# Row-wise cosine similarity of two 8192 by 8192 float32 matrices

A Trainium2 kernel in Tile, and a series of changes to it. Each change is traced through the code, then its result is given.

Thirty groups of 256 rows stream through three SBUF slots, with x and y loads alternating on the SP queue; the last four batches of 128 rows arrive in column pieces. TensorE turns each landed slot into one increment of `for_act` and one of `for_dve`; ScalarE then squares and sums each row, and VectorE forms the x·y dots, keeping part of x in the PSUM tile `side`. Semaphores for squared and used data tell SP when a slot may be overwritten. In the batches, the `Queue` objects count completions on each engine, and `parts` columns are reduced into `bsum` for batch 2 and into `base` for batch 3. Norms, the added 1e-8 and reciprocals follow, and transposes through PSUM lay the results out for two stores.

## The reference

~~~python
import numpy as np
def setup_inputs():
    return {
        "x": np.random.randn(8192, 8192).astype(np.float32),
        "y": np.random.randn(8192, 8192).astype(np.float32),
    }
def reference(x: np.ndarray, y: np.ndarray) -> np.ndarray:
    x_norm = np.linalg.norm(x, axis=1, keepdims=True)
    y_norm = np.linalg.norm(y, axis=1, keepdims=True)
    return np.sum(x * y, axis=1) / (x_norm.squeeze() * y_norm.squeeze() + 1e-8)
import numpy as _np_drawn
_drawn = setup_inputs
def setup_inputs():
    _np_drawn.random.seed(166764961)
    return _drawn()
~~~

## The kernel

This version passes the check below.

~~~python
from contextlib import ExitStack
import concourse.bass as bass
import concourse.tile as tile
from concourse import bass_utils, mybir
from concourse._compat import with_exitstack
FP32 = mybir.dt.float32
U8 = mybir.dt.uint8
ALU = mybir.AluOpType
ACTF = mybir.ActivationFunctionType
AX = mybir.AxisListType
EPS = 1e-8
XX, YY, XY = 0, 1, 2
DVE = mybir.EngineType.DVE
def first_load_and_last_wait(nc):
    blocks = nc.m.functions[0].blocks
    body = next(b for b in blocks if any(i.opcode == "DMACopy" for i in b.instructions))
    load = next(i for i in body.instructions if i.opcode == "DMACopy")
    assert not load.sync_info.on_wait
    opening = blocks[0]
    head = list(opening.instructions)
    at = 1 + next(n for n, i in enumerate(head)
                  if i.opcode == "ISA" and i.engine == load.engine)
    body.instructions = [i for i in body.instructions if i.name != load.name]
    opening.instructions = head[:at] + [load] + head[at:]
    closing = blocks[-1]
    for b in blocks:
        waits = [i for i in b.instructions
                 if i.sync_info and any(
                     "stored" in (w.ant_name or "") for w in i.sync_info.on_wait)]
        if waits:
            b.instructions = [i for i in b.instructions if i.name not in {w.name for w in waits}]
            closing.instructions = waits + list(closing.instructions)
class Queue:
    def __init__(self, engine, sem):
        self.engine, self.sem, self.count, self.seen = engine, sem, 0, {}
    def wait(self, *marks):
        need = {}
        for sem, n in marks:
            if self.seen.get(id(sem), 0) < n:
                need[id(sem)] = (sem, max(n, need.get(id(sem), (sem, 0))[1]))
        for key, (sem, n) in need.items():
            self.engine.wait_ge(sem, n)
            self.seen[key] = n
    def done(self, ins):
        ins.then_inc(self.sem, 1)
        self.count += 1
        return self.sem, self.count
@with_exitstack
def kernel_body(
    ctx: ExitStack,
    tc: tile.TileContext,
    x: bass.AP,
    y: bass.AP,
    out: bass.AP,
):
    nc = tc.nc
    nc.at_finalize(first_load_and_last_wait)
    P = nc.NUM_PARTITIONS
    n_rows, K = x.shape
    nt = n_rows // P
    NB, SLOTS = 4, 3
    G = (nt - NB) // 2
    R = G // SLOTS
    SIDE, BANK, VJUNK = 4096, 512, 3072
    CUT = 2 * K - SIDE
    xg = x[0:G * 2 * P, :].rearrange("(r a p j) k -> r a p (j k)", a=SLOTS, p=P, j=2)
    yg = y[0:G * 2 * P, :].rearrange("(r a p j) k -> r a p (j k)", a=SLOTS, p=P, j=2)
    xv = x.rearrange("(t p) k -> t p k", p=P)
    yv = y.rearrange("(t p) k -> t p k", p=P)
    PIECES = [
        [("x", 8192, "A"), ("y", 8192, "A")],
        [("x", 8192, "A"), ("y", 8192, "A")],
        [("x", 8192, "A"), ("y", 4736, "A"), ("y", 3456, "A")],
        [("x", 3968, "A"), ("y", 3200, "A"), ("x", 2176, "A"), ("y", 640, "V"),
         ("y", 1024, "A"), ("y", 1280, "A"), ("x", 896, "A"), ("y", 896, "A"),
         ("x", 768, "A"), ("y", 384, "A"), ("y", 384, "A"), ("x", 384, "V"),
         ("y", 384, "A")],
    ]
    sb = ctx.enter_context(tc.tile_pool(name="sb", bufs=1))
    ps = ctx.enter_context(tc.tile_pool(name="ps", bufs=1, space=bass.MemoryType.PSUM))
    slots = [sb.tile([P, 2 * K], FP32, name=f"slot{s}") for s in range(SLOTS)]
    side = ps.tile([P, SIDE], FP32, name="side")
    junk = sb.tile([P, K], U8, name="junk")
    vjunk = sb.tile([P, VJUNK], U8, name="vjunk")
    gsum = sb.tile([P, 3, R, 2 * SLOTS], FP32, name="gsum")
    gnorm = sb.tile([P, 2, 2 * G], FP32, name="gnorm")
    gden = sb.tile([P, 2 * G], FP32, name="gden")
    part = sb.tile([P, 1], FP32, name="part")
    bsum = sb.tile([P, 3, NB], FP32, name="bsum")
    bnorm = sb.tile([P, 2, NB], FP32, name="bnorm")
    bden = sb.tile([P, NB], FP32, name="bden")
    base = sb.tile([P, 3], FP32, name="base")
    fin = sb.tile([P, 1], FP32, name="fin")
    ident = sb.tile([P, P], FP32, name="ident")
    dummy = sb.tile([P, 1], FP32, name="dummy")
    orow = sb.tile([G, P, 2], FP32, name="orow")
    dots = sb.tile([NB, P], FP32, name="dots")
    orl = sb.tile([NB, P], FP32, name="orl")
    def sem(name):
        return tc.alloc_semaphore(name)
    landed = [sem(f"landed{s}") for s in range(SLOTS)]
    for_act, for_dve = sem("for_act"), sem("for_dve")
    squared, x_squared, y_squared, partial, x_used, y_used = (
        sem(n) for n in ("squared", "x_squared", "y_squared", "partial", "x_used", "y_used"))
    act, dve, pe, pool = (
        Queue(e, sem(n)) for e, n in (
            (nc.scalar, "act"), (nc.vector, "dve"), (nc.tensor, "pe"), (nc.gpsimd, "pool")))
    sp = Queue(nc.sync, None)
    def take(engine, s, n=1):
        engine.wait_ge(s, n).then_inc(s, -n)
    def square(src, acc, into=junk):
        return nc.scalar.activation(out=into, in_=src, func=ACTF.Square, accum_out=acc)
    def dot(a, b, acc, into, init=0.0):
        return nc.vector.tensor_tensor_reduce(
            out=into, in0=a, in1=b, scale=1.0, scalar=init, op0=ALU.mult, op1=ALU.add,
            accum_out=acc)
    def load(src, m):
        return nc.sync.dma_start(out=slots[m % SLOTS], in_=src).then_inc(landed[m % SLOTS], 16)
    class Piece:
        def __init__(self, b, n):
            self.which, self.w, self.engine = PIECES[b][n]
            before = [q for q in PIECES[b][:n] if q[0] == self.which]
            self.i, a = len(before), sum(q[1] for q in before)
            half = slots[b % SLOTS]
            xs, ys = half[:, a:a + self.w], half[:, K + a:K + a + self.w]
            self.x, self.src = xs, xs if self.which == "x" else ys
            self.dram = (xv if self.which == "x" else yv)[nt - NB + b, :, a:a + self.w]
            self.mark = (sem(f"piece{b}_{n}"), 16)
            self.over = []
    pieces = [[Piece(b, n) for n in range(len(PIECES[b]))] for b in range(NB)]
    with tc.tile_critical():
        load(xg[0, 0], 0)
        load(yg[0, 0], 1)
        load(xg[0, 1], 2)
        with nc.sync.Fori(0, R - 1) as r:
            for m in range(SLOTS, 3 * SLOTS):
                g, src = m // 2, (yg if m % 2 else xg)
                if (m - SLOTS) % 2:
                    take(nc.sync, y_squared)
                    take(nc.sync, y_used)
                else:
                    take(nc.sync, x_used)
                load(src[r + g // SLOTS, g % SLOTS], m)
        for m in range(2 * G - 3, 2 * G):
            if (m - SLOTS) % 2:
                take(nc.sync, y_squared)
                take(nc.sync, y_used)
            else:
                take(nc.sync, x_used)
            g, src = m // 2, (yg if m % 2 else xg)
            load(src[g // SLOTS, g % SLOTS], m)
        with nc.tensor.Fori(0, R):
            for m in range(2 * SLOTS):
                take(nc.tensor, landed[m % SLOTS], 16)
                nc.tensor.sem_inc(for_act, 1)
                nc.tensor.sem_inc(for_dve, 1)
        act.done(nc.scalar.memzero(dummy))
        act.wait((act.sem, 1))
        act.done(nc.scalar.sqrt(out=dummy, in_=dummy))
        with nc.scalar.Fori(0, R) as r:
            for m in range(2 * SLOTS):
                s, q, c = slots[m % SLOTS], (YY if m % 2 else XX), m // 2 * 2
                take(nc.scalar, for_act)
                for j in range(2):
                    square(s[:, j * K:(j + 1) * K], gsum[:, q, r, c + j:c + j + 1]).then_inc(
                        squared, 1)
                    take(nc.scalar, squared)
                nc.scalar.sem_inc(y_squared if m % 2 else x_squared, 1)
        with nc.Fori(0, R, engines=(DVE,), head_slot={DVE: 80}) as r:
            for a in range(SLOTS):
                xt, yt, c = slots[2 * a % SLOTS], slots[(2 * a + 1) % SLOTS], 2 * a
                take(nc.vector, for_dve)
                nc.vector.tensor_copy(out=side, in_=xt[:, CUT:])
                take(nc.vector, for_dve)
                take(nc.vector, x_squared)
                dot(xt[:, K:CUT], yt[:, K:CUT], part, xt[:, K:CUT]).then_inc(partial, 1)
                dot(xt[:, 0:K], yt[:, 0:K], gsum[:, XY, r, c:c + 1], xt[:, 0:K]).then_inc(
                    x_used, 1)
                take(nc.vector, partial)
                dot(side, yt[:, CUT:], gsum[:, XY, r, c + 1:c + 2], side, part).then_inc(
                    partial, 1)
                take(nc.vector, partial)
                nc.vector.sem_inc(y_used, 1)
        pool.done(nc.gpsimd.memset(ident, 0.0))
        pool.wait((pool.sem, 1))
        identity = pool.done(nc.gpsimd.affine_select(
            out=ident, in_=ident, compare_op=ALU.not_equal, fill=1.0, base=0,
            pattern=[[-1, P]], channel_multiplier=1))
        class Ring:
            def __init__(self, tile_, queue):
                self.tile, self.queue, self.at, self.live = tile_, queue, 0, []
            def room(self, w):
                if self.at + w > self.tile.shape[-1]:
                    self.at = 0
                a, self.at = self.at, self.at + w
                old = [k for k in self.live if k[0] < a + w and k[1] > a]
                self.live = [k for k in self.live if k not in old] + [(a, a + w, None)]
                self.queue.wait(*[k[2] for k in old])
                return self.tile[:, a:a + w]
            def done(self, ins):
                a, b, _ = self.live.pop()
                mark = self.queue.done(ins)
                self.live.append((a, b, mark))
                return mark
        manys = {}
        for b in range(NB):
            ny = sum(1 for q in pieces[b] if q.which == "y")
            if ny > 1:
                m = max(len(pieces[b]) - ny, ny - 1 if b == NB - 1 else ny)
                parts = sb.tile([P, 3, m], FP32, name=f"parts{b}")
                manys[b] = parts, pool.done(nc.gpsimd.memset(parts, 0.0))
        ring = {"A": Ring(junk, act), "V": Ring(vjunk, dve)}
        def reciprocal(norm, den, squared, dotted):
            dve.wait(squared, dotted)
            m = dve.done(nc.vector.tensor_mul(out=den, in0=norm[:, 0], in1=norm[:, 1]))
            dve.wait(m)
            m = dve.done(nc.vector.tensor_scalar_add(out=den, in0=den, scalar1=EPS))
            dve.wait(m)
            return dve.done(nc.vector.reciprocal(out=den, in_=den))
        def flat(t):
            return t.rearrange("p q r c -> p q (r c)")
        def take_slot(b):
            m = 2 * G - SLOTS + b
            if b < SLOTS:
                if m % 2:
                    take(nc.sync, y_squared)
                    take(nc.sync, y_used)
                else:
                    take(nc.sync, x_used)
            else:
                sp.wait(*freed[b - SLOTS])
        freed = {}
        stores = []
        last = NB - 1
        for b in range(NB):
            parts, m_zero = bsum[:, :, b:b + 1], None
            if b in manys:
                parts, m_zero = manys[b]
            take_slot(b)
            for p in pieces[b]:
                nc.sync.dma_start(out=p.src, in_=p.dram).then_inc(p.mark[0], 16)
            marks = []
            xmarks = []
            for n, p in enumerate(pieces[b]):
                chained = b == last and n == len(pieces[b]) - 1
                if not chained:
                    acc = parts[:, XX if p.which == "x" else YY, p.i:p.i + 1]
                    xy, init = parts[:, XY, p.i:p.i + 1], 0.0
                else:
                    dve.wait(*marks)
                    m_base = dve.done(nc.vector.tensor_reduce(
                        out=base, in_=parts, axis=AX.X, op=ALU.add))
                    acc, xy, init = fin, bsum[:, XY, b:b + 1], base[:, XY:XY + 1]
                zero = [m_zero] if m_zero else []
                if p.engine == "A":
                    act.wait(p.mark, *zero)
                    mk = ring["A"].done(square(p.src, acc, ring["A"].room(p.w)))
                else:
                    dve.wait(p.mark, *zero)
                    mk = ring["V"].done(dot(p.src, p.src, acc, ring["V"].room(p.w)))
                marks.append(mk)
                if p.which == "x":
                    xmarks.append((p.mark, mk))
                else:
                    over = p.w > VJUNK
                    dve.wait(p.mark, *zero, *[q[0] for q in xmarks],
                             *([q[1] for q in xmarks] if over else []),
                             *([m_base] if chained else []))
                    if over:
                        mk_dot = dve.done(dot(p.x, p.src, xy, p.x, init))
                    else:
                        mk_dot = ring["V"].done(
                            dot(p.x, p.src, xy, ring["V"].room(p.w), init))
                    marks.append(mk_dot)
                if chained:
                    m_fin, m_dot = mk, marks[-1]
                if b == last and n == 4:
                    act.wait(m_sum)
                    m_norm = act.done(nc.scalar.activation(
                        out=bnorm[:, :, 0:last], in_=bsum[:, 0:2, 0:last], func=ACTF.Sqrt))
                    m_den = reciprocal(bnorm[:, :, 0:last], bden[:, 0:last], m_norm, m_sum)
            if b in manys and b != last:
                dve.wait(*marks)
                m_sum = dve.done(nc.vector.tensor_reduce(
                    out=bsum[:, :, b:b + 1], in_=parts, axis=AX.X, op=ALU.add))
            freed[b] = marks
            if b == 0:
                act.wait(*[k for k in marks if k[0] is act.sem])
                m_norm = act.done(nc.scalar.activation(
                    out=gnorm, in_=flat(gsum)[:, 0:2], func=ACTF.Sqrt))
                m_g = reciprocal(gnorm, gden, m_norm, marks[-1])
                dve.wait(m_g)
                m_g = dve.done(nc.vector.tensor_mul(
                    out=gden, in0=flat(gsum)[:, XY], in1=gden))
                rows = []
                for j in range(2):
                    t = side[0:G, j * BANK:j * BANK + P]
                    pe.wait(identity, m_g)
                    mk = pe.done(nc.tensor.transpose(
                        out=t, in_=gden[:, j:2 * G:2], identity=ident))
                    dve.wait(mk)
                    rows.append(dve.done(nc.vector.tensor_copy(out=orow[:, :, j], in_=t)))
                stored = (sem("stored_groups"), 16)
            if b == 2:
                sp.wait(*rows)
                nc.sync.dma_start(
                    out=out[0:G * 2 * P].rearrange("(g q) -> g q", q=2 * P),
                    in_=orow.rearrange("g p j -> g (p j)")).then_inc(stored[0], 16)
        psl = [side[0:NB, j * BANK:j * BANK + P] for j in range(2, 4)]
        act.wait(m_base)
        m_xn = act.done(nc.scalar.activation(
            out=bnorm[:, 0, last:], in_=base[:, XX:XX + 1], func=ACTF.Sqrt))
        act.wait(m_fin)
        m_yn = act.done(nc.scalar.activation(
            out=bnorm[:, 1, last:], in_=fin, func=ACTF.Sqrt, bias=base[:, YY:YY + 1]))
        pe.wait(identity, m_dot)
        m_xy = pe.done(nc.tensor.transpose(out=psl[0], in_=bsum[:, XY, :], identity=ident))
        act.wait(m_xy)
        m_dots = act.done(nc.scalar.copy(out=dots, in_=psl[0]))
        dve.wait(m_xn, m_yn)
        mk = dve.done(nc.vector.tensor_scalar(
            out=bden[:, last:], in0=bnorm[:, 1, last:], scalar1=bnorm[:, 0, last:],
            scalar2=EPS, op0=ALU.mult, op1=ALU.add))
        dve.wait(mk)
        mk = dve.done(nc.vector.reciprocal(out=bden[:, last:], in_=bden[:, last:]))
        pe.wait(m_den, mk)
        mk = pe.done(nc.tensor.transpose(out=psl[1], in_=bden, identity=ident))
        dve.wait(mk, m_dots)
        mk = dve.done(nc.vector.tensor_mul(out=orl, in0=psl[1], in1=dots))
        sp.wait(mk)
        stored_last = (sem("stored_last"), 16)
        nc.sync.dma_start(
            out=out.rearrange("(t p) -> t p", p=P)[nt - NB:, :], in_=orl).then_inc(
                stored_last[0], 16)
        sp.wait(stored, stored_last)
_INS = ['x', 'y']
_OUTS = [((8192,), 'float32')]
def kernel(**inputs):
    import numpy as _np
    import concourse.bacc as _bacc
    import concourse.tile as _tile
    from concourse import mybir as _mybir
    from concourse.bass_utils import run_bass_kernel_spmd as _run
    nc = _bacc.Bacc("TRN2", target_bir_lowering=False, num_devices=1)
    arrays, args = {}, []
    for name in _INS:
        a = _np.ascontiguousarray(inputs[name])
        if a.dtype.kind in "iu":
            a = a.astype(_np.int64)
        arrays[f"in_{name}_dram"] = a
        args.append(nc.dram_tensor(f"in_{name}_dram", a.shape, _mybir.dt.from_np(a.dtype), kind="ExternalInput").ap())
    for i, (shape, dtype) in enumerate(_OUTS):
        dt = _mybir.dt.from_np(_np.dtype(dtype))
        args.append(nc.dram_tensor(f"out_{i}_dram", shape, dt, kind="ExternalOutput").ap())
    with _tile.TileContext(nc) as tc:
        kernel_body(tc, *args)
    r = _run(nc, [arrays], core_ids=[0])
    got = tuple(r.results[0][f"out_{i}_dram"] for i in range(len(_OUTS)))
    return got[0]
~~~

## The check

Each version is built for the chip and then run in the instruction-level simulator with its race detector on. The run must end, and the outputs must be finite and agree with the reference within bounds. A version can fail by a data race (a PSUM bank conflict among them), a semaphore race, a deadlock, NaN or inf, wrong values, a read of memory that it has not written, or a refusal by the build. The simulator fills memory that was never written with NaN and refuses most reads of bytes that still belong to an earlier tile. Tile gives a tile its slot at its first write; tiles of one tag take their slots in the order in which the code first writes them, while other ready work may be reordered; a deadlock over slots is found when the kernel is built.

## Change 1, to the kernel above

~~~diff
--- before.py
+++ after.py
@@ -10,18 +10,17 @@
 AX = mybir.AxisListType
 EPS = 1e-8
 XX, YY, XY = 0, 1, 2
-DVE = mybir.EngineType.DVE
 def first_load_and_last_wait(nc):
     blocks = nc.m.functions[0].blocks
     body = next(b for b in blocks if any(i.opcode == "DMACopy" for i in b.instructions))
-    load = next(i for i in body.instructions if i.opcode == "DMACopy")
-    assert not load.sync_info.on_wait
+    loads = [i for i in body.instructions if i.opcode == "DMACopy"][:4]
+    assert not any(i.sync_info.on_wait for i in loads)
     opening = blocks[0]
     head = list(opening.instructions)
     at = 1 + next(n for n, i in enumerate(head)
-                  if i.opcode == "ISA" and i.engine == load.engine)
-    body.instructions = [i for i in body.instructions if i.name != load.name]
-    opening.instructions = head[:at] + [load] + head[at:]
+                  if i.opcode == "ISA" and i.engine == loads[0].engine)
+    body.instructions = [i for i in body.instructions if i.name not in {k.name for k in loads}]
+    opening.instructions = head[:at] + loads + head[at:]
     closing = blocks[-1]
     for b in blocks:
         waits = [i for i in b.instructions
@@ -98,10 +97,11 @@
     orl = sb.tile([NB, P], FP32, name="orl")
     def sem(name):
         return tc.alloc_semaphore(name)
+    first = sem("first")
     landed = [sem(f"landed{s}") for s in range(SLOTS)]
     for_act, for_dve = sem("for_act"), sem("for_dve")
-    squared, x_squared, y_squared, partial, x_used, y_used = (
-        sem(n) for n in ("squared", "x_squared", "y_squared", "partial", "x_used", "y_used"))
+    squared, x_squared, y_squared, partial, used = (
+        sem(n) for n in ("squared", "x_squared", "y_squared", "partial", "used"))
     act, dve, pe, pool = (
         Queue(e, sem(n)) for e, n in (
             (nc.scalar, "act"), (nc.vector, "dve"), (nc.tensor, "pe"), (nc.gpsimd, "pool")))
@@ -116,6 +116,7 @@
             accum_out=acc)
     def load(src, m):
         return nc.sync.dma_start(out=slots[m % SLOTS], in_=src).then_inc(landed[m % SLOTS], 16)
+    again = [*landed, for_act, for_dve, squared, x_squared, y_squared, partial]
     class Piece:
         def __init__(self, b, n):
             self.which, self.w, self.engine = PIECES[b][n]
@@ -125,38 +126,34 @@
             xs, ys = half[:, a:a + self.w], half[:, K + a:K + a + self.w]
             self.x, self.src = xs, xs if self.which == "x" else ys
             self.dram = (xv if self.which == "x" else yv)[nt - NB + b, :, a:a + self.w]
-            self.mark = (sem(f"piece{b}_{n}"), 16)
-            self.over = []
+            self.mark = (again.pop() if again and b == NB - 1 else sem(f"piece{b}_{n}"), 16)
     pieces = [[Piece(b, n) for n in range(len(PIECES[b]))] for b in range(NB)]
     with tc.tile_critical():
-        load(xg[0, 0], 0)
+        for start, step in ((0, 8), (4, 8), (2, 4), (1, 2)):
+            nc.sync.dma_start(
+                out=slots[0][start::step], in_=xg[0, 0, start::step]).then_inc(
+                    landed[0] if step == 2 else first, 16)
         load(yg[0, 0], 1)
         load(xg[0, 1], 2)
         with nc.sync.Fori(0, R - 1) as r:
             for m in range(SLOTS, 3 * SLOTS):
                 g, src = m // 2, (yg if m % 2 else xg)
-                if (m - SLOTS) % 2:
-                    take(nc.sync, y_squared)
-                    take(nc.sync, y_used)
-                else:
-                    take(nc.sync, x_used)
+                take(nc.sync, used)
                 load(src[r + g // SLOTS, g % SLOTS], m)
         for m in range(2 * G - 3, 2 * G):
-            if (m - SLOTS) % 2:
-                take(nc.sync, y_squared)
-                take(nc.sync, y_used)
-            else:
-                take(nc.sync, x_used)
+            sp.wait((used, m - 2 * G + SLOTS + 1))
             g, src = m // 2, (yg if m % 2 else xg)
             load(src[g // SLOTS, g % SLOTS], m)
+        nc.tensor.wait_ge(first, 48)
         with nc.tensor.Fori(0, R):
             for m in range(2 * SLOTS):
                 take(nc.tensor, landed[m % SLOTS], 16)
                 nc.tensor.sem_inc(for_act, 1)
                 nc.tensor.sem_inc(for_dve, 1)
-        act.done(nc.scalar.memzero(dummy))
-        act.wait((act.sem, 1))
-        act.done(nc.scalar.sqrt(out=dummy, in_=dummy))
+        nc.scalar.memzero(dummy).then_inc(squared, 1)
+        take(nc.scalar, squared)
+        nc.scalar.sqrt(out=dummy, in_=dummy).then_inc(squared, 1)
+        take(nc.scalar, squared)
         with nc.scalar.Fori(0, R) as r:
             for m in range(2 * SLOTS):
                 s, q, c = slots[m % SLOTS], (YY if m % 2 else XX), m // 2 * 2
@@ -166,7 +163,7 @@
                         squared, 1)
                     take(nc.scalar, squared)
                 nc.scalar.sem_inc(y_squared if m % 2 else x_squared, 1)
-        with nc.Fori(0, R, engines=(DVE,), head_slot={DVE: 80}) as r:
+        with nc.vector.Fori(0, R) as r:
             for a in range(SLOTS):
                 xt, yt, c = slots[2 * a % SLOTS], slots[(2 * a + 1) % SLOTS], 2 * a
                 take(nc.vector, for_dve)
@@ -175,12 +172,13 @@
                 take(nc.vector, x_squared)
                 dot(xt[:, K:CUT], yt[:, K:CUT], part, xt[:, K:CUT]).then_inc(partial, 1)
                 dot(xt[:, 0:K], yt[:, 0:K], gsum[:, XY, r, c:c + 1], xt[:, 0:K]).then_inc(
-                    x_used, 1)
+                    used, 1)
                 take(nc.vector, partial)
                 dot(side, yt[:, CUT:], gsum[:, XY, r, c + 1:c + 2], side, part).then_inc(
                     partial, 1)
                 take(nc.vector, partial)
-                nc.vector.sem_inc(y_used, 1)
+                take(nc.vector, y_squared)
+                nc.vector.sem_inc(used, 1)
         pool.done(nc.gpsimd.memset(ident, 0.0))
         pool.wait((pool.sem, 1))
         identity = pool.done(nc.gpsimd.affine_select(
@@ -220,13 +218,8 @@
         def flat(t):
             return t.rearrange("p q r c -> p q (r c)")
         def take_slot(b):
-            m = 2 * G - SLOTS + b
             if b < SLOTS:
-                if m % 2:
-                    take(nc.sync, y_squared)
-                    take(nc.sync, y_used)
-                else:
-                    take(nc.sync, x_used)
+                sp.wait((used, SLOTS + 1 + b))
             else:
                 sp.wait(*freed[b - SLOTS])
         freed = {}
@@ -302,8 +295,8 @@
                     rows.append(dve.done(nc.vector.tensor_copy(out=orow[:, :, j], in_=t)))
                 stored = (sem("stored_groups"), 16)
             if b == 2:
-                sp.wait(*rows)
-                nc.sync.dma_start(
+                act.wait(*rows)
+                nc.scalar.dma_start(
                     out=out[0:G * 2 * P].rearrange("(g q) -> g q", q=2 * P),
                     in_=orow.rearrange("g p j -> g (p j)")).then_inc(stored[0], 16)
         psl = [side[0:NB, j * BANK:j * BANK + P] for j in range(2, 4)]
~~~

The change splits the first load into four strided loads, merges `x_used` and `y_used` into `used`, reuses older semaphores for last-batch pieces and issues the group store from ScalarE. Two things are to be checked: whether each semaphore popped from `again` is zero and idle when its piece increments it, and whether each `used` increment follows every ScalarE and VectorE access to the slot it frees.

`again` holds nine semaphores, popped from the end: pieces 0 to 8 of the last batch get `partial` first and `landed[0]` last. Their loads follow `sp.wait(*freed[b - SLOTS])` on `freed[0]`, marks that ScalarE and VectorE raise after their group loops. By then increments and takes balance: 60 on `for_act`, `for_dve` and `partial`, 30 on `x_squared` and `y_squared`, 122 on `squared`, and 20 sixteens on each `landed`. The split first load covers `0::8`, `4::8`, `2::4` and `1::2`, all 128 partitions; `first` must reach 48, its full sum, and `landed[0]` proves the fourth part.

For x, `used` rides on the dot over `xt[:, 0:K]`, queued behind `take(nc.vector, x_squared)`, the copy into `side` and the dot over `xt[:, K:CUT]`. The Trainium skill's PSUM page calls VectorE's queue strict FIFO. For y, takes of `partial` and `y_squared` precede `nc.vector.sem_inc(used, 1)`. The 60 increments alternate in load order: SP's loop takes 54, and later waits ask for 1 to 6.

Verdict: it passes the check.

Result: the version passed the check.

## Change 2, on top of change 1

~~~diff
--- before.py
+++ after.py
@@ -144,7 +144,7 @@
             sp.wait((used, m - 2 * G + SLOTS + 1))
             g, src = m // 2, (yg if m % 2 else xg)
             load(src[g // SLOTS, g % SLOTS], m)
-        nc.tensor.wait_ge(first, 48)
+        take(nc.tensor, landed[0], 48)
         with nc.tensor.Fori(0, R):
             for m in range(2 * SLOTS):
                 take(nc.tensor, landed[m % SLOTS], 16)
~~~

The change replaces TensorE's wait for 48 on `first` with a take of 48 from `landed[0]`, and leaves the four opening loads as they are. Two things are to be checked: whether `landed[0]` can reach 48 before the TensorE loop starts, and whether the partitions loaded under `first` are known to have landed before ScalarE and VectorE read `slots[0]`.

Of the four opening loads, three increment `first`; only the one with `step == 2` increments `landed[0]`, by 16. `take(nc.tensor, landed[0], 48)` stands before TensorE's loop and needs 48. The next load into slot 0 is `m` = 3 in SP's loop, behind `take(nc.sync, used)`. `used` first rises with VectorE's dot over `xt[:, 0:K]` for the first group, and VectorE begins that group with `take(nc.vector, for_dve)`. `for_dve` is raised inside the TensorE loop. TensorE waits for SP with `landed[0]` at 16, SP waits for VectorE with `used` at 0, and VectorE waits for TensorE with `for_dve` at 0. ScalarE hangs on `for_act` in the same way.

The second place is not reached. The loads over `0::8`, `4::8` and `2::4` fill 64 partitions and report to `first`, and the removed line was the wait that read it. The take of 48 comes before any reader of `slots[0]` is released, so the circle is met first.

Verdict: it deadlocks.

Result: the version deadlocked.

~~~text
DeadlockException: Deadlock detected!
simulate(): machine quiescent with 5 timeline(s) still parked — deadlock:
  Core 0: SP waits for DVE, DVE waits for SP.
  The program has branches, so an instruction said to be still to come may never run.
  Core 0: SP is stuck at I-94 (EventSemaphore, just before kernel.py:118): used (Sem110) is 0 and must be >= 1. DVE I-643 (ISA, kernel.py:114) would add 1, but comes 8 instructions after I-192, where DVE is stuck; 5 more instructions would add to it.
  Core 0: DVE is stuck at I-192 (EventSemaphore, just before kernel.py:170): for_dve (Sem105) is 0 and must be >= 1. SP I-310 (DMACopy, kernel.py:234) would add 16, but comes 34 instructions after I-94, where SP is stuck; 6 more instructions would add to it.
[cut]
~~~

## Change 3, on top of change 1

~~~diff
--- before.py
+++ after.py
@@ -13,7 +13,7 @@
 def first_load_and_last_wait(nc):
     blocks = nc.m.functions[0].blocks
     body = next(b for b in blocks if any(i.opcode == "DMACopy" for i in b.instructions))
-    loads = [i for i in body.instructions if i.opcode == "DMACopy"][:4]
+    loads = [i for i in body.instructions if i.opcode == "DMACopy"][:2]
     assert not any(i.sync_info.on_wait for i in loads)
     opening = blocks[0]
     head = list(opening.instructions)
@@ -61,6 +61,7 @@
     G = (nt - NB) // 2
     R = G // SLOTS
     SIDE, BANK, VJUNK = 4096, 512, 3072
+    HEAD = 16
     CUT = 2 * K - SIDE
     xg = x[0:G * 2 * P, :].rearrange("(r a p j) k -> r a p (j k)", a=SLOTS, p=P, j=2)
     yg = y[0:G * 2 * P, :].rearrange("(r a p j) k -> r a p (j k)", a=SLOTS, p=P, j=2)
@@ -129,10 +130,8 @@
             self.mark = (again.pop() if again and b == NB - 1 else sem(f"piece{b}_{n}"), 16)
     pieces = [[Piece(b, n) for n in range(len(PIECES[b]))] for b in range(NB)]
     with tc.tile_critical():
-        for start, step in ((0, 8), (4, 8), (2, 4), (1, 2)):
-            nc.sync.dma_start(
-                out=slots[0][start::step], in_=xg[0, 0, start::step]).then_inc(
-                    landed[0] if step == 2 else first, 16)
+        nc.sync.dma_start(out=slots[0][0:HEAD], in_=xg[0, 0, 0:HEAD]).then_inc(first, 16)
+        nc.sync.dma_start(out=slots[0][HEAD:], in_=xg[0, 0, HEAD:]).then_inc(landed[0], 16)
         load(yg[0, 0], 1)
         load(xg[0, 1], 2)
         with nc.sync.Fori(0, R - 1) as r:
@@ -144,7 +143,7 @@
             sp.wait((used, m - 2 * G + SLOTS + 1))
             g, src = m // 2, (yg if m % 2 else xg)
             load(src[g // SLOTS, g % SLOTS], m)
-        nc.tensor.wait_ge(first, 48)
+        nc.tensor.wait_ge(first, 16)
         with nc.tensor.Fori(0, R):
             for m in range(2 * SLOTS):
                 take(nc.tensor, landed[m % SLOTS], 16)
~~~

The change splits the first load into partitions 0 to 15 and 16 to 127 instead of four strided parts, moves two loads to the opening block and waits for 16 on `first`. Two things are to be checked: whether the waits on `first` and `landed[0]` together cover all 128 partitions of `slots[0]`, and whether `[:2]` selects exactly those two loads, free of waits.

The first DMA writes `slots[0][0:HEAD]`, 16 partitions, and adds 16 to `first`. The second writes `slots[0][HEAD:]`, the other 112, and adds 16 to `landed[0]`. TensorE runs `nc.tensor.wait_ge(first, 16)` and then takes 16 from `landed[0]` before it raises `for_act` and `for_dve`, which ScalarE and VectorE take before touching the slot. Each threshold equals everything its semaphore has been sent, one DMA's full 16, so 16 + 112 = 128 partitions are proved. Later fills bring `landed[0]` to 20 sixteens against 20 takes, so it is zero when piece 8 of the last batch reuses it.

The two `nc.sync.dma_start` lines are the first statements of the critical section, ahead of `load(yg[0, 0], 1)`, `load(xg[0, 1], 2)` and SP's first `take(nc.sync, used)`. The slice `[:2]` over the `DMACopy` list therefore picks exactly this pair, and no wait precedes either, so the assertion holds. The expression for `at` is unchanged from the version it starts from, and the two slot loads stay in the body.

Verdict: it passes the check.

Result: the version passed the check.

## Change 4, on top of change 1

~~~diff
--- before.py
+++ after.py
@@ -144,7 +144,7 @@
             sp.wait((used, m - 2 * G + SLOTS + 1))
             g, src = m // 2, (yg if m % 2 else xg)
             load(src[g // SLOTS, g % SLOTS], m)
-        nc.tensor.wait_ge(first, 48)
+        nc.tensor.wait_ge(first, 16)
         with nc.tensor.Fori(0, R):
             for m in range(2 * SLOTS):
                 take(nc.tensor, landed[m % SLOTS], 16)
~~~

The change lowers TensorE's wait on `first` from 48 to 16, while three of the four opening loads still increment that semaphore by 16 each. Two things are to be checked: whether a value of 16 on `first` proves that all three of those loads have landed, and whether the take of 16 from `landed[0]` covers the remaining partitions of `slots[0]`.

Three opening loads add 16 each to `first`: `0::8` and `4::8` with 16 partitions apiece, and `2::4` with 32. SP issues them one after another with no wait between, so all three can be in flight while the count climbs to 48. `nc.tensor.wait_ge(first, 16)` accepts a third of that. The Trainium skill's DMA page says that completion is not FIFO per issuing engine, and that when DMAs in flight share a semaphore one load's early engine completions can fill another's count. The value 16 can thus come from any of the three loads or from a mix, and it proves none of them complete.

The take of 16 from `landed[0]` does cover the load over `1::2`, the 64 odd partitions. TensorE then raises `for_act` and `for_dve`; ScalarE squares `s[:, j * K:(j + 1) * K]` and VectorE copies `xt[:, CUT:]` over all 128 partitions. The order breaks at the wait on `first`.

Verdict: it fails with a semaphore race.

Result: the version failed with a semaphore race.

~~~text
SemaphoreRace: PE (I-116) waits for semaphore $100 first >= 16, which can be met by SP (I-83) (incremented it to 16) and also by SP (I-85) (incremented it to 48): on hardware the wait may pass after either.
~~~

## Change 5, on top of change 3

~~~diff
--- before.py
+++ after.py
@@ -271,7 +271,7 @@
                     m_norm = act.done(nc.scalar.activation(
                         out=bnorm[:, :, 0:last], in_=bsum[:, 0:2, 0:last], func=ACTF.Sqrt))
                     m_den = reciprocal(bnorm[:, :, 0:last], bden[:, 0:last], m_norm, m_sum)
-            if b in manys and b != last:
+            if ny > 1 and b != last:
                 dve.wait(*marks)
                 m_sum = dve.done(nc.vector.tensor_reduce(
                     out=bsum[:, :, b:b + 1], in_=parts, axis=AX.X, op=ALU.add))
@@ -294,8 +294,8 @@
                     rows.append(dve.done(nc.vector.tensor_copy(out=orow[:, :, j], in_=t)))
                 stored = (sem("stored_groups"), 16)
             if b == 2:
-                act.wait(*rows)
-                nc.scalar.dma_start(
+                sp.wait(*rows)
+                nc.sync.dma_start(
                     out=out[0:G * 2 * P].rearrange("(g q) -> g q", q=2 * P),
                     in_=orow.rearrange("g p j -> g (p j)")).then_inc(stored[0], 16)
         psl = [side[0:NB, j * BANK:j * BANK + P] for j in range(2, 4)]
~~~

The change tests `ny > 1` instead of `b in manys` before the batch reduction and moves the group store from the ScalarE queue back to the SP queue. Two things are to be checked: whether the value `ny` holds at that test leaves `bsum[:, :, b:b + 1]` with each batch's sums, and whether `orow` is fully written before the SP store reads it.

`ny` is assigned in the earlier `manys` loop, whose last pass is batch 3 with 8 y pieces. In the batch loop it therefore holds 8 throughout, and `if ny > 1 and b != last:` is true for batches 0, 1 and 2. Batch 2 reduces its two-column `parts` into `bsum[:, :, 2:3]`, as it should. For batches 0 and 1, `parts` is `bsum[:, :, b:b + 1]` itself, so the `tensor_reduce` sums an axis of length 1 and writes each value back unchanged, after `dve.wait(*marks)` has covered both squares and the dot. The norm step's `act.wait(m_sum)` names batch 2's reduction, which VectorE's FIFO queue runs after the other two.

`orow` is filled by `nc.vector.tensor_copy(out=orow[:, :, j], in_=t)` for `j` = 0 and 1, and both marks go into `rows`. `sp.wait(*rows)` keeps the larger count of the same semaphore, so both columns are written before the SP store is issued. Those marks need no pieces beyond those of batch 0, which SP has already issued, so no circle forms.

Verdict: it passes the check.

Result: the version passed the check.

## Change 6, on top of change 1

~~~diff
--- before.py
+++ after.py
@@ -131,8 +131,7 @@
     with tc.tile_critical():
         for start, step in ((0, 8), (4, 8), (2, 4), (1, 2)):
             nc.sync.dma_start(
-                out=slots[0][start::step], in_=xg[0, 0, start::step]).then_inc(
-                    landed[0] if step == 2 else first, 16)
+                out=slots[0][start::step], in_=xg[0, 0, start::step]).then_inc(landed[0], 16)
         load(yg[0, 0], 1)
         load(xg[0, 1], 2)
         with nc.sync.Fori(0, R - 1) as r:
@@ -144,7 +143,7 @@
             sp.wait((used, m - 2 * G + SLOTS + 1))
             g, src = m // 2, (yg if m % 2 else xg)
             load(src[g // SLOTS, g % SLOTS], m)
-        nc.tensor.wait_ge(first, 48)
+        take(nc.tensor, landed[0], 48)
         with nc.tensor.Fori(0, R):
             for m in range(2 * SLOTS):
                 take(nc.tensor, landed[m % SLOTS], 16)
~~~

The change makes all four strided opening loads increment `landed[0]` and has TensorE take 48 from it before its loop takes 16. Two things are to be checked: whether those two takes pass only once all four loads have landed in full, and whether TensorE may decrement `landed[0]` while increments from these loads are still outstanding.

Four opening loads add 16 each to `landed[0]`, 64 in all, and `take(nc.tensor, landed[0], 48)` asks for three loads' worth while all four can be in flight. The Trainium skill's DMA page says that completion is not FIFO per issuing engine. The value 48 can be reached by `0::8`, `4::8` and `2::4`, or by a set that includes `1::2` while one of the others is still moving. The same wait is met by different sets of increments, so it orders TensorE behind no definite load: a semaphore race.

The take also subtracts 48 while the fourth load's 16 may be outstanding. The loop's take at `m` = 0 asks for 16 more, and 48 + 16 = 64; the next load to raise `landed[0]`, `m` = 3, sits behind `take(nc.sync, used)`. ScalarE and VectorE are released only after both takes, so by count the data would be whole on a chip. What is broken is the simulator's rule that a wait has one definite set of increments that meets it.

Verdict: it fails with a semaphore race.

Result: the version failed with a semaphore race.

~~~text
SemaphoreRace: PE (I-114) waits for semaphore $101 landed0 >= 48, which can be met by SP (I-83) (incremented it to 16), SP (I-84) (incremented it to 32), SP (I-85) (incremented it to 48) and also by SP (I-84) (incremented it to 32), SP (I-85) (incremented it to 48), SP (I-86) (incremented it to 64): on hardware the wait may pass after either.
~~~

## Change 7, on top of change 3

~~~diff
--- before.py
+++ after.py
@@ -13,14 +13,14 @@
 def first_load_and_last_wait(nc):
     blocks = nc.m.functions[0].blocks
     body = next(b for b in blocks if any(i.opcode == "DMACopy" for i in b.instructions))
-    loads = [i for i in body.instructions if i.opcode == "DMACopy"][:2]
-    assert not any(i.sync_info.on_wait for i in loads)
+    load = next(i for i in body.instructions if i.opcode == "DMACopy")
+    assert not load.sync_info.on_wait
     opening = blocks[0]
     head = list(opening.instructions)
     at = 1 + next(n for n, i in enumerate(head)
-                  if i.opcode == "ISA" and i.engine == loads[0].engine)
-    body.instructions = [i for i in body.instructions if i.name not in {k.name for k in loads}]
-    opening.instructions = head[:at] + loads + head[at:]
+                  if i.opcode == "ISA" and i.engine == load.engine)
+    body.instructions = [i for i in body.instructions if i.name != load.name]
+    opening.instructions = head[:at] + [load] + head[at:]
     closing = blocks[-1]
     for b in blocks:
         waits = [i for i in b.instructions
@@ -61,7 +61,6 @@
     G = (nt - NB) // 2
     R = G // SLOTS
     SIDE, BANK, VJUNK = 4096, 512, 3072
-    HEAD = 16
     CUT = 2 * K - SIDE
     xg = x[0:G * 2 * P, :].rearrange("(r a p j) k -> r a p (j k)", a=SLOTS, p=P, j=2)
     yg = y[0:G * 2 * P, :].rearrange("(r a p j) k -> r a p (j k)", a=SLOTS, p=P, j=2)
@@ -98,7 +97,6 @@
     orl = sb.tile([NB, P], FP32, name="orl")
     def sem(name):
         return tc.alloc_semaphore(name)
-    first = sem("first")
     landed = [sem(f"landed{s}") for s in range(SLOTS)]
     for_act, for_dve = sem("for_act"), sem("for_dve")
     squared, x_squared, y_squared, partial, used = (
@@ -130,8 +128,7 @@
             self.mark = (again.pop() if again and b == NB - 1 else sem(f"piece{b}_{n}"), 16)
     pieces = [[Piece(b, n) for n in range(len(PIECES[b]))] for b in range(NB)]
     with tc.tile_critical():
-        nc.sync.dma_start(out=slots[0][0:HEAD], in_=xg[0, 0, 0:HEAD]).then_inc(first, 16)
-        nc.sync.dma_start(out=slots[0][HEAD:], in_=xg[0, 0, HEAD:]).then_inc(landed[0], 16)
+        load(xg[0, 0], 0)
         load(yg[0, 0], 1)
         load(xg[0, 1], 2)
         with nc.sync.Fori(0, R - 1) as r:
@@ -143,7 +140,6 @@
             sp.wait((used, m - 2 * G + SLOTS + 1))
             g, src = m // 2, (yg if m % 2 else xg)
             load(src[g // SLOTS, g % SLOTS], m)
-        nc.tensor.wait_ge(first, 16)
         with nc.tensor.Fori(0, R):
             for m in range(2 * SLOTS):
                 take(nc.tensor, landed[m % SLOTS], 16)
@@ -271,7 +267,7 @@
                     m_norm = act.done(nc.scalar.activation(
                         out=bnorm[:, :, 0:last], in_=bsum[:, 0:2, 0:last], func=ACTF.Sqrt))
                     m_den = reciprocal(bnorm[:, :, 0:last], bden[:, 0:last], m_norm, m_sum)
-            if b in manys and b != last:
+            if ny > 1 and b != last:
                 dve.wait(*marks)
                 m_sum = dve.done(nc.vector.tensor_reduce(
                     out=bsum[:, :, b:b + 1], in_=parts, axis=AX.X, op=ALU.add))
@@ -294,8 +290,8 @@
                     rows.append(dve.done(nc.vector.tensor_copy(out=orow[:, :, j], in_=t)))
                 stored = (sem("stored_groups"), 16)
             if b == 2:
-                act.wait(*rows)
-                nc.scalar.dma_start(
+                sp.wait(*rows)
+                nc.sync.dma_start(
                     out=out[0:G * 2 * P].rearrange("(g q) -> g q", q=2 * P),
                     in_=orow.rearrange("g p j -> g (p j)")).then_inc(stored[0], 16)
         psl = [side[0:NB, j * BANK:j * BANK + P] for j in range(2, 4)]
~~~

The change restores a single first load on `landed[0]`, removes `first` and its wait, tests `ny > 1` before the batch reduction and returns the group store to SP. Two things are to be checked: whether one take of 16 from `landed[0]` covers all of `slots[0]`, and whether the value `ny` holds at that test leaves `bsum[:, :, b:b + 1]` with each batch's sums.

`load(xg[0, 0], 0)` is one DMA into all 128 partitions of `slots[0]`, adding 16 to `landed[0]`. TensorE's take at `m` = 0 needs that full 16 before it raises `for_act` and `for_dve`, which the two readers take first. Slot 0 receives 20 group loads against 20 takes of 16, so `landed[0]` is zero when piece 8 of the last batch reuses it. The hook's `next` picks this same load, which has no wait in front of it.

`ny` keeps the value of the `manys` loop's last pass, 8, so the reduction runs for batches 0, 1 and 2. Batch 2 sums two columns of its own `parts` into `bsum[:, :, 2:3]`. In batches 0 and 1, `parts` is already `bsum[:, :, b:b + 1]`; summing one column into itself returns the same value, and `dve.wait(*marks)` puts it after both squares and the dot. The SP store follows `sp.wait(*rows)`, which covers both copies into `orow`; those depend on batch 0, whose loads SP issued earlier.

Verdict: it passes the check.

Result: the version passed the check.
